# A change to a kernel

A Trainium2 kernel in Tile. Each change is traced through the code before it is run; then its result is given, and at the end why.

## The inputs

From the reference program:

~~~python
D_MODEL = 1024
BATCH = 1
SEQ = 512
DEPTH = 2
N_MIXERS = 3
MEM_LEN = 256
DA_HEADS = 8
DA_HEAD_DIM = 64
DA_QBLOCK = 128
ROPE_THETA = 10000.0
POOL_WINDOWS = (2, 4, 8, 16)
POOL_GROUPS = len(POOL_WINDOWS)
POOL_GROUP_DIM = D_MODEL // POOL_GROUPS
RET_HEADS = 4
RET_QK_DIM = D_MODEL // RET_HEADS
RET_V_DIM = 2 * RET_QK_DIM
RET_CHUNK = 128
XA_HEADS = 4
XA_HEAD_DIM = D_MODEL // XA_HEADS
D_FF = 2816
DEEPNORM_ALPHA = (2 * DEPTH) ** 0.25
DEEPNORM_BETA = (8 * DEPTH) ** -0.25
LN_EPS = 1e-5
N_DA = len(range(0, DEPTH, N_MIXERS))
N_POOL = len(range(1, DEPTH, N_MIXERS))
N_RET = len(range(2, DEPTH, N_MIXERS))
kernel_name = "hybrid_diffattn_pool_retention_deepnorm"
_drawn_inputs = setup_inputs
def setup_inputs(seed: int = 0) -> dict:
    key = jax.random.key(seed)
    ks = jax.random.split(key, 24)
    f32 = jnp.float32
    D, F = D_MODEL, D_FF
    nrm = lambda k, shape, std: jax.random.normal(k, shape, f32) * std
    x = nrm(ks[0], (BATCH, SEQ, D), 1.0)
    mem = nrm(ks[1], (BATCH, MEM_LEN, D), 1.0)
    offset = jax.random.randint(ks[2], (BATCH, 1), 0, 4096, dtype=jnp.int32)
    positions = (jnp.arange(SEQ, dtype=jnp.int32)[None, :] + offset).astype(jnp.int32)
    ffn_w_in = nrm(ks[3], (DEPTH, 2, D, 2 * F), D ** -0.5)
    ffn_w_out = nrm(ks[4], (DEPTH, 2, F, D), F ** -0.5 * DEEPNORM_BETA)
    ln_g = 1.0 + nrm(ks[5], (DEPTH, 4, D), 0.02)
    ln_b = nrm(ks[6], (DEPTH, 4, D), 0.02)
    da_w_qkv = nrm(ks[7], (N_DA, D, 3 * DA_HEADS * 2 * DA_HEAD_DIM), D ** -0.5)
    da_w_o = nrm(ks[8], (N_DA, DA_HEADS * 2 * DA_HEAD_DIM, D),
                 (DA_HEADS * 2 * DA_HEAD_DIM) ** -0.5 * DEEPNORM_BETA)
    da_lam_q = nrm(ks[9], (N_DA, 2, DA_HEAD_DIM), 0.1)
    da_lam_k = nrm(ks[10], (N_DA, 2, DA_HEAD_DIM), 0.1)
    da_subln_g = 1.0 + nrm(ks[11], (N_DA, 2 * DA_HEAD_DIM), 0.02)
    pool_w = nrm(ks[12], (N_POOL, POOL_GROUPS, POOL_GROUP_DIM, POOL_GROUP_DIM),
                 POOL_GROUP_DIM ** -0.5 * DEEPNORM_BETA)
    pool_b = nrm(ks[13], (N_POOL, POOL_GROUPS, POOL_GROUP_DIM), 0.02)
    pool_scale = 1.0 + nrm(ks[14], (N_POOL, D), 0.02)
    ret_w_qkvg = nrm(ks[15], (N_RET, D, 2 * RET_HEADS * RET_QK_DIM + 2 * RET_HEADS * RET_V_DIM),
                     D ** -0.5)
    ret_w_o = nrm(ks[16], (N_RET, RET_HEADS * RET_V_DIM, D),
                  (RET_HEADS * RET_V_DIM) ** -0.5 * DEEPNORM_BETA)
    xa_wq = nrm(ks[17], (DEPTH, D, D), D ** -0.5)
    xa_wkv = nrm(ks[18], (DEPTH, D, 2 * D), D ** -0.5)
    xa_wo = nrm(ks[19], (DEPTH, D, D), D ** -0.5 * DEEPNORM_BETA)
    return {"x": x, "mem": mem, "positions": positions,
            "ffn_w_in": ffn_w_in, "ffn_w_out": ffn_w_out, "ln_g": ln_g, "ln_b": ln_b,
            "da_w_qkv": da_w_qkv, "da_w_o": da_w_o, "da_lam_q": da_lam_q,
            "da_lam_k": da_lam_k, "da_subln_g": da_subln_g,
            "pool_w": pool_w, "pool_b": pool_b, "pool_scale": pool_scale,
            "ret_w_qkvg": ret_w_qkvg, "ret_w_o": ret_w_o,
            "xa_wq": xa_wq, "xa_wkv": xa_wkv, "xa_wo": xa_wo}
def setup_inputs(seed=0):
    import zlib
    import numpy as np
    out = dict(_drawn_inputs(seed))
    spreads = {}
    factors = {'da_lam_q': 8.0, 'da_subln_g': 23.537, 'pool_b': 4.029, 'pool_scale': 25.197}
    for name, (base, spread) in spreads.items():
        noise = np.random.default_rng([zlib.crc32(name.encode()), seed]).standard_normal(out[name].shape)
        drawn = base * np.exp(spread * noise) if base else spread * noise
        out[name] = __import__('jax').numpy.asarray(drawn.astype(out[name].dtype))
    for name, factor in factors.items():
        out[name] = (out[name] * factor).astype(out[name].dtype)
    return out
~~~

## The kernel

This version passes the check below. Parts that the changes do not touch are left out, as marked.

~~~python
import math
from contextlib import ExitStack, contextmanager, nullcontext
import numpy as np
import concourse.bass as bass
import concourse.tile as tile
from concourse import mybir
F32 = mybir.dt.float32
F32R = mybir.dt.float32r
I32 = mybir.dt.int32
AF = mybir.ActivationFunctionType
ALU = mybir.AluOpType
AX = mybir.AxisListType
PSUM = bass.MemoryType.PSUM
P = 128
D = 1024
S = 512
NT = S // P
KC = D // P
DFF = 2816
FC = DFF // P
DEPTH = 2
MEM = 256
ALPHA = (2 * DEPTH) ** 0.25
EPS = 1e-5
DA_H = 8
DA_DK = 64
XA_H = 4
WINDOWS = (2, 4, 8, 16)
LAM_INIT = 0.8 - 0.6 * math.exp(-0.3 * 0)
NEG = -float(2.0**100)
BAND = P + 16
V_FIRST, LEAD, GAP = 6, 6000, 900
W_SC, W_T, W_O, W_E = (1.1, 1.4, 1.8, 2.2), (0.5, 0.7, 0.9, 1.1), (0.4, 0.8, 0.6, 1.1), (0.6, 0.8)
LT, LO, LS = 2, 3, 4
HALVES = (slice(0, DA_DK), slice(DA_DK, P))
FFN_TURNS = (((0, 1, 2), ()), ((3, 4), (0, 1)), ((5, 6), (2, 3)), ((7, 8), (4, 5)), ((9, 10), (6, 7)))
FFN_LAST = (8, 9, 10)
GATES = {"xa": (1, 2)}
LAST = ((0, 0), (0, 1), (1, 0), (1, 1), (0, 2), (1, 2), (0, 3), (1, 3))
TURNS = ((1, 2), (0, 3))
APART, ROUND, LINE = 64, 512, 0
INV_FREQ_BITS = (
# ... lines 43 to 47 left out
def _two_pi_pieces():
    two_pi = 2.0 * math.pi
    pieces, rest = [], two_pi
    for bits in (11, 11, 11):
        e = math.floor(math.log2(abs(rest)))
        unit = 2.0 ** (e - bits + 1)
        c = math.floor(rest / unit) * unit
        pieces.append(c)
        rest -= c
    pieces.append(rest)
    return pieces
# ... lines 59 to 74 left out
WAIT = object()
def drain(units):
    for _ in units:
        pass
class Trunk:
    def __init__(self, tc, a, out, upto=8):
        self.tc, self.nc, self.a, self.out, self.upto = tc, tc.nc, a, out, upto
        self.side, self.late, self.gates = [], [], []
    def split(self, hi, lo, src):
        return (
            self.nc.scalar.copy(hi, src),
            self.nc.vector.tensor_sub(lo, src, hi.bitcast(F32)),
        )
    def split_scaled(self, hi, lo, src, scale):
        self.nc.scalar.activation(hi, src, AF.Copy, scale=scale)
        self.nc.vector.scalar_tensor_tensor(
            lo, src, scale, hi.bitcast(F32), ALU.mult, ALU.subtract
        )
    def act(self, tag, shape=(P, S), dtype=F32R):
        return self.phase[tag].tile(list(shape), dtype, tag=tag, name=tag, bufs=self.bufs[tag])
    def pair(self, tag, shape=(P, S)):
        return self.act(tag, shape), self.act(tag, shape)
    def pool(self, name, **k):
        return self.tc.tile_pool(name=name, bufs=1, reuse_waits="tile", **k)
    def pad(self, ctx, nbytes):
        if nbytes:
            pool = ctx.enter_context(self.pool("pad"))
            pool.tile([P, nbytes // 4], F32, tag="pad", name="pad")
    def to_x(self, ctx):
        self.pad(ctx, ROUND - APART)
    def to_w(self, ctx):
        self.pad(ctx, APART)
    @contextmanager
    def phase_pool(self, gain, spare, **bufs):
        self.gain, self.spare, self.bufs, self.phase = gain, spare, bufs, {}
        with ExitStack() as ctx:
            for t in bufs:
                if t == "_x":
                    self.to_x(ctx)
                else:
                    self.phase[t] = ctx.enter_context(self.pool(t))
            yield
    @contextmanager
    def stage_pools(self, w, raw, order):
        with ExitStack() as ctx:
            self.stage = {}
            for n in order:
                if n == order[0]:
                    self.to_w(ctx)
                if n == "mem":
                    self.to_x(ctx)
                self.stage[n] = ctx.enter_context(self.pool(n))
            self.banks = {n: ctx.enter_context(self.pool(n, space=PSUM)) for n in ("px", "py", "yz")}
            self.w_bufs, self.raw_bufs, self.aux_turn = w, raw, 0
            yield
    def raw_tile(self, shape, tag="raw"):
        return self.stage[tag].tile([P] + list(shape), F32, tag=tag, name=tag, bufs=self.raw_bufs[tag])
    def mm(self, name):
        return self.mmp.tile([P, S], F32, tag="mm", name=name)
    def aux(self, name, tag=None):
        if tag is None:
            tag = list(self.banks)[self.aux_turn % 3]
            self.aux_turn += 1
        return self.banks[tag].tile([P, S], F32, tag=tag, name=name, bufs=2)
    def small(self, tag, shape=(P, 2)):
        return self.smallp.tile(list(shape), F32, tag=tag, name=tag)
    def tmp(self, tag, shape=(P, S)):
        return self.act(tag, shape, F32)
    def mm3(self, out, w, x, start, stop, again=False):
        mm = self.nc.tensor.matmul
        mm(out, w[0], x[0], start=start, stop=False, skip_group_check=again)
        mm(out, w[0], x[1], start=False, stop=False, skip_group_check=again)
        self.last_mm = mm(out, w[1], x[0], start=False, stop=stop, skip_group_check=again)
        return 3 * max(107, out.shape[-1] * 0.42)
    def weave(self, main, side, gap, lead=0):
        self.clock, credit, weight = 0, -lead, 1.0
        for ns in main:
            self.clock += ns
            credit += ns
            while credit >= gap * weight:
                credit -= gap * weight
                weight = next(side, WAIT)
                if weight is WAIT:
                    credit, weight = 0, 1.0
                weight = weight or 1.0
        self.clock = float("inf")
        drain(side)
    def raw(self, shape, src):
        t = self.raw_tile(shape)
        self.nc.sync.dma_start(t, src)
        return t
    def raw_cols(self, w, c0, width=256):
        raw = self.raw_tile((8, 256))
        self.nc.sync.dma_start(
            raw[:, :, :width], w[:, c0 : c0 + width].rearrange("(k p) n -> p k n", p=P)
        )
        return raw
    def split_weights(self, hi, lo, src):
        if not self.gates:
            return self.split(hi, lo, src)
        gate = self.gates.pop(0)
        act, dve = self.turned if gate == NT and not self.late else self.ends[min(gate, NT - 1)]
        with self.tc.issue_after(act.ins):
            first = self.nc.scalar.copy(hi, src)
        with self.tc.issue_after(dve.ins):
            return first, self.nc.vector.tensor_sub(lo, src, hi.bitcast(F32))
    def hl(self, shape):
        return (
            self.stage["wh"].tile(shape, F32R, tag="wh", name="wh", bufs=self.w_bufs),
            self.stage["wl"].tile(shape, F32R, tag="wl", name="wl", bufs=self.w_bufs),
        )
    def load(self, shape, src, homes=None):
        t = homes.pop(0) if homes else self.raw_tile(shape)
        self.nc.sync.dma_start(t, src)
        return t
    def load_cols(self, w, c0, homes=None):
        cols = [w[:, c0 + j * P : c0 + (j + 1) * P] for j in range(2)]
        return [self.load([KC, P], c.rearrange("(k p) n -> p k n", p=P), homes) for c in cols]
    def load_wide(self, w, c0, homes=None):
        rows = [w[j * S : (j + 1) * S, c0 : c0 + 256] for j in range(2)]
        return [self.load([4, 256], r.rearrange("(k p) n -> p k n", p=P), homes) for r in rows]
    def halves(self, raw):
        w = self.hl(list(raw.shape))
        self.weight_splits.append(self.split_weights(w[0], w[1], raw))
        return w
    def halves_wide(self, raws):
        ws = [self.halves(raw) for raw in raws]
        return [(w[0][:, i], w[1][:, i]) for w in ws for i in range(4)]
    def cols(self, raw, j):
        w = self.hl([P, 8, P])
        self.split_weights(w[0], w[1], raw[:, :, j * P : (j + 1) * P])
        return w
    def raw_heads(self, w, c0):
        raw = self.raw_tile((2, KC, P))
        for j in range(2):
            c = c0 + j * P
            self.nc.sync.dma_start(raw[:, j], w[:, c : c + P].rearrange("(k p) n -> p k n", p=P))
        return raw
    def cols_rope(self, raw, j):
        nc = self.nc
        w = self.hl([P, 8, P])
        src = raw[:, j].rearrange("p k (m h q e) -> p (k m) q h e", m=2, h=2, q=2)
        hi, lo = (t.rearrange("p k (m q h e) -> p (k m) q h e", m=2, q=2, h=2) for t in w)
        nc.scalar.copy(hi, src)
        for q in range(2):
            nc.vector.tensor_sub(lo[:, :, q], src[:, :, q], hi[:, :, q].bitcast(F32))
        return w
    def wide(self, raw):
        got = []
        for j in range(0, 8, 4):
            t = self.hl([P, 4, 256])
            self.split_weights(t[0], t[1], raw[:, j : j + 4])
            got += [(t[0][:, i], t[1][:, i]) for i in range(4)]
        return got
    def rows(self, w, k0, kn, c0, homes=None):
        got = []
        for k in range(0, kn, 4):
            n = min(4, kn - k)
            r0 = (k0 + k) * P
            src = lambda j, n: w[r0 + j * P : r0 + (j + n) * P, c0 : c0 + S].rearrange(
                "(k p) n -> p k n", p=P
            )
            if self.raw_bufs["raw"] > 2:
                raws = [self.load([2, S], src(j, 2)) for j in range(0, n, 2)]
            else:
                raw = self.raw_tile((4, S))
                self.nc.sync.dma_start(raw[:, :n], src(0, n))
                raws = [raw[:, j : j + 2] for j in range(0, n, 2)]
            if homes:
                got += [home() for home in homes]
                for j, t in enumerate(got):
                    self.split(t[0], t[1], raws[j // 2][:, j % 2])
# ... lines 247 to 250 left out
    def xs(self, k, t0=0, t1=S):
        h, j = divmod(k, 4)
        return self.xh[h][:, j, t0:t1], self.xl[h][:, j, t0:t1]
    def project(self, out, w, parts=((0, S),)):
        for t0, t1 in parts:
            for k in range(KC):
                yield self.mm3(
                    out[:, t0:t1],
                    (w[0][:, k], w[1][:, k]),
                    self.xs(k, t0, t1),
                    start=k == 0,
                    stop=k == KC - 1,
                )
    def load_row(self, tag, row):
        if self.wide_gain:
            got = [self.tmp(tag, (P, D))]
        else:
            got = [self.tmp(tag) for _ in range(2)]
        n = D // len(got)
        for i, t in enumerate(got):
            src = row[None, i * n : (i + 1) * n]
            self.nc.sync.dma_start(t, src.to_broadcast([P, n]))
        return got
    def begin_ln(self, layer, i, scale):
        self.ln_scale, self.wide_gain = scale, self.gain[0] != "pooled"
        self.ln_gb = [
            self.load_row(tag, self.a[n][layer, i]) for tag, n in zip(self.gain, ("ln_g", "ln_b"))
        ]
        self.ends, self.adds, self.starts = [], {}, []
        self.ln_next = ("pool" if layer else "da", "xa", "ffn", "ffn")[i]
        self.next_gates = GATES.get(self.ln_next, ())
        self.ln_sums = [
            self.smallp.tile([P, 2], F32, tag=f"sums{t}", name="sums", bufs=1) for t in range(NT)
        ]
        self.last_ln = layer * 4 + i + 1 == self.upto
        self.make_xt = not self.last_ln and self.ln_next != "pool"
        if self.make_xt:
            self.new_xt()
    def ln_add(self, t, half, scale, ps):
        X = self.X[t][:, half * S : (half + 1) * S]
        self.adds[half, t] = self.nc.vector.scalar_tensor_tensor(
            X, X, scale, ps, ALU.mult, ALU.add, accum_out=self.ln_sums[t][:, half : half + 1]
        )
    def ln_token(self, t):
# ... lines 295 to 298 left out
        nc.vector.tensor_scalar(mean, s[:, 0:1], s[:, 1:2], -1.0 / D, ALU.add, ALU.mult)
        if self.last_ln or not self.wide_gain:
            cols = [slice(half * S, (half + 1) * S) for half in range(2)]
        else:
            cols = [slice(0, D)]
        if self.wide_gain:
            g, b = ([x[0][:, c] for c in cols] for x in (g, b))
        y = [X[:, c] for c in cols]
        if self.last_ln and t == NT - 1:
            y = [self.tmp(self.spare) for _ in range(2)]
# ... lines 309 to 313 left out
        nc.gpsimd.tensor_tensor(rstd, var, self.mhalf[:, 0:1], ALU.pow)
        for i, c in enumerate(cols):
            begin = nc.vector.scalar_tensor_tensor(y[i], X[:, c], mean, g[i], ALU.add, ALU.mult)
        for i, c in enumerate(cols):
            end = nc.vector.scalar_tensor_tensor(X[:, c], y[i], rstd, b[i], ALU.mult, ALU.add)
            if self.last_ln:
# ... lines 320 to 327 left out
    def summed(self, half, t, scale, ps):
        self.ln_add(t, half, scale, ps)
        if self.late and (half, t) in TURNS:
            self.turn_late(len(self.late) - 1)
        if half:
            self.ln_token(t)
    def turn_late(self, wait=0):
        while self.late[wait:]:
            t = self.late.pop(0)
            for half in range(2):
                self.turn(t, half)
    def new_xt(self):
        self.xh = [self.xtp.tile([P, 4, S], F32R, tag="xh", name="xh") for _ in range(2)]
        self.xl = [self.xtp.tile([P, 4, S], F32R, tag="xl", name="xl") for _ in range(2)]
        self.factors = self.factor_views()
    def turn(self, t, half, two_pass=None):
        pt = self.aux("pt", "px" if "ra" in self.stage else None).rearrange("p (c n) -> p c n", c=4)
        c0 = half * S
        with self.behind() if self.last_mm else nullcontext():
            self.transpose4(pt, [self.X[t][:, c0 + j * P : c0 + (j + 1) * P] for j in range(4)])
        o = slice(t * P, (t + 1) * P)
        if self.ln_next == "ffn":
            hi, lo = self.factors[half]
        else:
            hi, lo = self.xh[half], self.xl[half]
        self.turned = self.split(hi[:, :, o], lo[:, :, o], pt)
    def queue_behind(self, ins, first):
        info = mybir.DependencyInfo(mybir.DependencyClass.NoSync, mybir.DependencyReason.DATA)
        self.tc.add_manual_dep(ins.ins, first.ins.name, info, reason="queue_behind")
    def behind(self):
        return self.tc.issue_after(self.last_mm.ins)
    def transpose4(self, pt, blocks):
        for j, b in enumerate(blocks):
            self.nc.tensor.transpose(pt[:, j], b, self.ident)
    def to_tokens(self, parts, w, k0, kn, first, last, scale, homes=(None, None)):
        nc = self.nc
        ws = [None, None]
        for half, t in LAST if last else sorted(LAST):
            c, o = slice(half * S, (half + 1) * S), slice(t * P, (t + 1) * P)
            if t == 0:
                ws[half] = self.rows(w, k0, kn, half * S, homes[half])
            ps = self.mm("ps")
            for k in range(kn):
                h = parts[k]
                yield self.mm3(ps, (h[0][:, o], h[1][:, o]), ws[half][k], k == 0, k == kn - 1)
            if last:
                self.summed(half, t, scale if first else 1.0, ps)
            else:
                X = self.X[t][:, c]
# ... lines 377 to 379 left out
    def ffn(self, layer, j, ln, beside=None):
        w_in, w_out = self.a["ffn_w_in"][layer, j], self.a["ffn_w_out"][layer, j]
        self.seven_of, self.factors = {}, self.factor_tiles()
        def start(turn):
            ups, down = FFN_TURNS[turn]
            early = (2, 1, 1) if turn == 0 else (0, 0)
            got = [self.up(w_in, u, lane, early[lane]) for lane, u in enumerate(ups)]
            if down:
                got.append(self.down(down, w_out, 2.0 * ALPHA if down[0] == 0 else 1.0))
            for n, g in enumerate(got):
                next(g)
                if turn == n == 0 and self.load_rest:
                    self.load_rest.pop()()
            return got
        works = start(0)
# ... lines 395 to 407 left out
        next(second)
        n = len(FFN_TURNS)
        for turn in range(n):
            behind = turn == n - 1
            for step in range(1 if turn == 0 else 0, 9 if behind else 7):
# ... lines 413 to 418 left out
                if beside and step == turn + 2 == 2:
                    beside()
                for w in works[: None if not behind or step > 1 else -1]:
                    next(w, None)
            works = coming
        drain(works[0])
    def factor_views(self):
        views = [t.rearrange("p a (b n) -> p (a b) n", n=2 * P) for t in self.xh + self.xl]
        got = [v[:, i : i + 4] for v in views for i in (0, 4)]
        return list(zip(got[:4], got[4:]))
    def factor_tiles(self):
        new = lambda: [self.act("xe", (P, 4, 2 * P)) for _ in range(3)]
        return self.factor_views() + list(zip(new(), new()))
    def second_factors(self):
        nc, F, H = self.nc, self.factors, 2 * P
        s1, s2, a21, s3 = (self.tmp(f"b{i}", (P, 4, H)) for i in range(1, 5))
        def part(i, x, o=slice(0, H)):
            self.split(F[i][0][:, :, o], F[i][1][:, :, o], x)
        for t in (2, 3):
            o = slice(t % 2 * P, (t % 2 + 1) * P)
            pts = []
            for half in range(2):
                pt = self.aux("pt", (("py", "yz"), ("px", "py"))[t % 2][half])
                pt = pt.rearrange("p (c n) -> p c n", c=4)
                c0 = half * S
                with self.behind():
                    self.transpose4(pt, [self.X[t][:, c0 + j * P : c0 + (j + 1) * P] for j in range(4)])
                pts.append(pt)
            nc.scalar.copy(a21[:, :, o], pts[0])
# ... lines 448 to 451 left out
        raw = [self.tmp("hb", (P, 4, H)) for _ in range(2)]
# ... lines 453 to 464 left out
    def up(self, w, u, lane, early):
        nc, H = self.nc, 2 * P
        def source(row, col):
            c0 = (col - 1) * DFF + u * H
            return w[(row - 1) * S : row * S, c0 : c0 + H].rearrange("(k p) n -> p k n", p=P)
        def load(tag, *block):
            t = self.raw_tile((4, H), tag)
            nc.sync.dma_start(t, source(*block))
            return t
        def more(t, *block):
            nc.gpsimd.dma_start(t, source(*block), accum_op=ALU.add)
        def operand(raw):
            v = self.hl([P, 4, H])
            splits.append(self.split(v[0], v[1], raw))
            return v
        def product(ps, v, a, start=False):
            x = self.factors[a]
            for j in range(2):
                o = slice(j * P, (j + 1) * P)
                for k in range(4):
                    self.mm3(
                        ps[:, j], (v[0][:, k, o], v[1][:, k, o]), (x[0][:, k], x[1][:, k]),
                        start and j == k == 0, j == 1 and k == 3, True,
                    )
# ... lines 489 to 492 left out
        yz = "py" if third else "yz"
        ra = load("ra", 1, 1)
        rc = load("rc", 2, 1)
        yield
        v = operand(ra)
# ... lines 498 to 510 left out
        y = bank(self.aux("y", yz))
        product(y, v2 or operand(rc), 1, True)
        hr = self.tmp("hr", (P, 2, S))
        h1, h2 = hr[:, :, :H], hr[:, :, H:]
# ... lines 515 to 519 left out
        more(ra, 2, 2)
        rd = load("rc", 2, 2)
        p5 = sp()
        nc.scalar.copy(p5, z)
# ... lines 524 to 562 left out
    def down(self, pairs, w, scale):
        nc = self.nc
        r0 = pairs[0] * 2 * P
        rows = w[r0 : r0 + 4 * P].rearrange("(k c p) n -> p c k n", c=2, p=P)
        def load(i, c, half):
            t = self.tmp(f"b{i}", (P, 2, S))
            nc.sync.dma_start(t, rows[:, c - 1, :, (half - 1) * S : half * S])
            return t
        b11, b21, b12, b22 = load(1, 1, 1), load(2, 2, 1), load(3, 1, 2), load(4, 2, 2)
        yield
        hs = [self.seven_of[u] for u in pairs]
        def operand(raw):
            t = self.hl([P, 2, S])
            self.split(t[0], t[1], raw)
            return [(t[0][:, i], t[1][:, i]) for i in range(2)]
        def more(t, x):
            nc.vector.tensor_tensor(t, t, x, ALU.add)
        def product(ps, b, a, ws, start=False):
            o = slice(b * P, (b + 1) * P)
            for k in range(2):
                h, l = hs[k][a]
                self.mm3(ps, (h[:, o], l[:, o]), ws[k], start and k == 0, k == 1, not start)
        started = set()
        def add(ps, t, half):
            X = self.X[t][:, half * S : (half + 1) * S]
            by = 1.0 if (t, half) in started else scale
            started.add((t, half))
            op = ALU.subtract if half else ALU.add
            nc.vector.scalar_tensor_tensor(X, X, by, ps, ALU.mult, op)
        B = range(2)
# ... lines 593 to 636 left out
    def plain_down(self, w, layer, j, ln):
        tiles = [[self.raw_tile((2, S), t) for t in ("ra", "ra", "rc")]]
        tiles.append([self.tmp(t, (P, 2, S)) for t in ("b4", "b3", "b2")])
        for half in range(2):
            for t, u in zip(tiles[half], FFN_LAST):
                src = w[u * 2 * P : (u + 1) * 2 * P, half * S : (half + 1) * S]
                self.nc.sync.dma_start(t, src.rearrange("(c p) n -> p c n", p=P))
        yield
        if (layer, j) == (1, 0):
# ... lines 646 to 674 left out
    def rope_tables(self):
# ... lines 676 to 680 left out
        V = nc.vector
        V.tensor_copy(ang, pi32)
        V.tensor_scalar(ang, ang, self.rope[:, 0:1], None, ALU.mult)
        M = float(1.5 * 2**23)
        def rounded(dst, src, by):
            V.tensor_scalar(dst, src, float(np.float32(by)), M, ALU.mult, ALU.add)
            V.tensor_scalar(dst, dst, M, None, ALU.subtract)
        def less(m, c):
            V.scalar_tensor_tensor(r, m, -c, r, ALU.mult, ALU.add)
# ... lines 690 to 708 left out
    def lam(self):
# ... lines 710 to 715 left out
        d = self.ropep.tile([P, 2], F32, name="lam_d")
        nc.vector.tensor_reduce(d, lq, AX.X, ALU.add)
        nc.scalar.activation(d, d, AF.Exp)
        n = self.ropep.tile([P, 1], F32, name="nlam")
# ... lines 720 to 722 left out
    def da_values(self, h, vs):
        raw = self.raw_cols(self.a["da_w_qkv"][0], 2 * D + h * P)
        ws = self.wide(raw)
        for t in range(0, NT, 2):
            ps = self.mm("v").rearrange("p (t n) -> p t n", t=2)
            for i in range(2):
                o = (t + i) * P
                for k in range(KC):
                    yield self.mm3(ps[:, i], self.xs(k, o, o + P), ws[k], k == 0, k == KC - 1)
            self.turn_late()
            v = self.act("v", (P, 2, 2, 2, P))
# ... lines 734 to 736 left out
    def da_rope(self, ps):
        nc = self.nc
        t1, t2 = self.tmp("rt"), self.tmp("rt")
        nc.vector.stream_shuffle(t2, ps, [(i + 16) % 32 for i in range(32)])
        nc.vector.tensor_tensor(t1, ps, self.ropeC, ALU.mult)
        nc.gpsimd.tensor_tensor(t2, t2, self.ropeS, ALU.mult)
        nc.vector.tensor_tensor(t1, t1, t2, ALU.add)
        return t1
    def da_query(self, ps):
        nc, t = self.nc, self.da_rope(ps)
        got = [self.act("qk") for m in range(2)]
        scale = DA_DK**-0.5
        for m, q in enumerate(got):
            here, there = HALVES[m], HALVES[1 - m]
            nc.scalar.activation(q[here], t[here], AF.Copy, scale=scale)
            nc.vector.scalar_tensor_tensor(
                q[there], t[here], scale, q[here].bitcast(F32), ALU.mult, ALU.subtract
            )
        return got
    def da_key(self, ps):
        nc, t = self.nc, self.da_rope(ps)
        his, los = [self.act("qk") for m in range(2)], self.low_keys[len(self.heads) % 2]
        for m in range(2):
            here, there = HALVES[m], HALVES[1 - m]
            hi, lo = his[m], los[m]
            nc.scalar.copy(hi[here], t[here])
            nc.vector.tensor_sub(lo[here], t[here], hi[here].bitcast(F32))
            nc.scalar.copy(hi[there], hi[here].bitcast(F32))
        return his, los
# ... lines 766 to 787 left out
    def da_turn(self, st, i):
        pt = self.aux("pt").rearrange("p (c n) -> p c n", c=NT)
        p = st.pop(("p", i))
        self.transpose4(pt, [p[:, j * P : (j + 1) * P] for j in range(i + 1)])
        a = self.pair("a", (P, NT, P))
        self.split(a[0][:, : i + 1], a[1][:, : i + 1], pt[:, : i + 1])
        st["a", i] = a
    def da_out(self, st, i):
# ... lines 796 to 798 left out
        if i % 2 == 0:
            st["po"] = self.aux("po").rearrange("p (i s e) -> p i s e", i=2, s=2)
        a, o, po, mm = st.pop(("a", i)), st["o"], st["po"], nc.tensor.matmul
        for j in range(i + 1):
            v = st["v"][j][:, st["h"] % 2]
# ... lines 804 to 823 left out
    def da_scale(self, st):
        o, f = st["o"], st["f"]
        for i in range(NT):
            self.nc.scalar.activation(o[:, i], o[:, i], AF.Copy, scale=f[:, i : i + 1])
    def da_turn_out(self, st):
        pt, o = self.aux("pt"), st.pop("o")
        self.transpose4(pt.rearrange("p (c n) -> p c n", c=NT), [o[:, i] for i in range(NT)])
        hi, lo = self.pair("oT")
        self.split_scaled(hi, lo, pt, self.subg)
        return hi, lo
    def da_main(self):
        w, w_o = self.a["da_w_qkv"][0], self.a["da_w_o"][0]
        for n in range(0, DA_H, 2):
            vs = []
            if n < V_FIRST:
                yield from self.da_values(n, vs)
            rq, rk = self.raw_heads(w, n * P), self.raw_heads(w, D + n * P)
            for h in range(n, n + 2):
                q = self.mm("q")
                yield from self.project(q, self.cols_rope(rq, h % 2))
                q = self.da_query(q)
                k = self.mm("k")
                yield from self.project(k, self.cols_rope(rk, h % 2))
                k = self.da_key(k)
                sm = self.small("sd", (P, NT, 2))
# ... lines 849 to 852 left out
    def da_side(self):
        n = DA_H * NT
        for s in range(n + LS + 2):
            h, i = divmod(s, NT)
            if s < n:
                while h >= len(self.heads) or self.clock < self.heads[h][0] + LEAD:
                    yield WAIT
                self.da_scores(self.heads[h][1], i)
# ... lines 861 to 866 left out
            if 0 <= s - LO < n:
                while len(self.heads[h][1]["v"]) < NT:
                    yield WAIT
                self.da_out(self.heads[h][1], i)
# ... lines 871 to 879 left out
    def diff_attention(self, layer, ln):
        self.nlam = self.lam()
        self.low_keys = [self.pair("low") for i in range(2)]
        for pair in self.low_keys:
            for m, t in enumerate(pair):
                self.nc.gpsimd.memset(t[HALVES[1 - m]].bitcast(F32), 0.0)
        self.heads, self.oT = [], [None] * DA_H
        self.weave(self.da_main(), self.da_side(), GAP)
        self.begin_ln(layer, ln, 1.0)
        home = lambda tag: lambda: self.pair(tag)
        homes = [[home("qk")] * 4, [home("low"), home("low"), home("p"), home("p")]]
        drain(self.to_tokens(self.oT[4:], self.a["da_w_o"][0], 4, 4, False, True, ALPHA, homes))
    def pool_bands(self):
        nc, L = self.nc, self.layerp
        braw = self.tmp("hb", (P, 4, 2, BAND))
        nc.sync.dma_start(braw, self.a["band"])
        self.bandh, self.bandf = (L.tile([P, 4, BAND], F32R, name=n) for n in ("bandh", "bandf"))
        self.bandl = L.tile([P, 4, 16], F32R, name="bandl")
        nc.scalar.copy(self.bandh, braw[:, :, 0])
        nc.scalar.copy(self.bandf, braw[:, :, 1])
        nc.vector.tensor_sub(
            self.bandl, braw[:, :, 1, :16], self.bandf[:, :, :16].bitcast(F32)
        )
    def pool_weights(self):
        nc = self.nc
        w = self.a["pool_w"][0].rearrange("g k n -> (g k) n")
        rows = self.a["pool_b"].rearrange("l g c -> l (g c)")
        sc, self.shift = self.tmp("ps", (P, D)), self.tmp("ps", (P, D))
        nc.sync.dma_start(sc, self.a["pool_scale"].to_broadcast([P, D]))
        nc.sync.dma_start(self.shift, rows.to_broadcast([P, D]))
        nc.gpsimd.tensor_tensor(self.shift, self.shift, sc, ALU.mult)
        nc.gpsimd.tensor_scalar(self.shift, self.shift, 1.0 / ALPHA, None, ALU.mult)
        self.pool_w = self.load_wide(w, 0)
        for half, t in enumerate(self.pool_w):
            for g in range(2):
                r = t[:, 2 * g : 2 * g + 2]
                c0 = half * S + g * 256
                f = sc[:, None, c0 : c0 + 256].to_broadcast([P, 2, 256])
                nc.gpsimd.tensor_tensor(r, r, f, ALU.mult)
    def pool_mixer(self, layer, ln):
        nc = self.nc
        bandh, bandf, bandl = self.bandh, self.bandf, self.bandl
        self.new_xt()
        xs = [[], []]
        for t in range(NT):
            for half in range(2):
                j = 2 * (t % 2) + half
                x = self.xh[t // 2][:, j], self.xl[t // 2][:, j]
                self.split(x[0], x[1], self.X[t][:, half * S : (half + 1) * S])
                xs[half].append(x)
        pooled = []
        mm = nc.tensor.matmul
        yield
        self.pool_weights()
        for t in range(NT):
            nc.gpsimd.tensor_tensor(self.X[t], self.X[t], self.shift, ALU.add)
        for c in range(KC):
            g = c // 2
            half, o = c // 4, slice((c % 4) * P, (c % 4 + 1) * P)
            pp = self.aux("pp")
            with self.behind():
                for t in range(NT):
                    xh, xl = (x[:, o] for x in xs[half][t])
                    n = BAND if t < NT - 1 else P
                    out = pp[:, t * P : t * P + n]
                    m = (bandf if t == 0 else bandh)[:, g, :n]
                    mm(out, xh, m, start=t == 0, stop=False, skip_group_check=True)
                    if t == 0:
                        m0 = bandl[:, g]
                        mm(out[:, :16], xh, m0, start=False, stop=False, skip_group_check=True)
                    mm(out, xl, m, start=False, stop=t == NT - 1, skip_group_check=True)
            q = self.pair("pooled")
            self.split(q[0], q[1], pp)
            pooled.append(q)
            yield
        wg = self.halves_wide(self.pool_w)
        self.begin_ln(layer, ln, 1.0)
        for t in range(NT):
            o = slice(t * P, (t + 1) * P)
            for half in range(2):
                ps = self.aux("ps")
                for j in range(2):
                    g = half * 2 + j
                    for k in range(2):
                        q = pooled[2 * g + k]
                        self.mm3(
                            ps[:, j * 256 : (j + 1) * 256],
                            (q[0][:, o], q[1][:, o]),
                            wg[2 * g + k],
                            k == j == 0,
                            k == 1 and j == 1,
                            True,
                        )
                self.ln_add(t, half, ALPHA, ps)
                yield
            self.turn_late()
            self.ln_token(t)
    def turn_memory(self, tag):
        nc = self.nc
        src = self.a["mem"][0].rearrange("(m p) (h d) -> p m h d", p=P, h=2)
        raw = [[self.tmp(tag) for h in range(2)] for m in range(2)]
        for m in range(2):
            for h in range(2):
                nc.sync.dma_start(raw[m][h], src[:, m, h])
        self.memT = []
        for c in range(0, KC, 2):
            pt = self.aux("pt").rearrange("p (c m n) -> p c m n", c=2, m=2)
            for i in range(2):
                for m in range(2):
                    o = (c + i) % 4 * P
                    self.nc.tensor.transpose(pt[:, i, m], raw[m][c // 4][:, o : o + P], self.ident)
            t = self.mem_tile(c)
            self.split(t[:, 0], t[:, 1], pt.rearrange("p c m n -> p c (m n)"))
        self.stage["mem"].tile([P, (480 - LINE) // 4], F32, name="mempad")
    def mem_tile(self, c):
        t = self.stage["mem"].tile([P, 2, 2, MEM], F32R, name=f"mem{c}")
        self.memT += [(t[:, 0, i], t[:, 1, i]) for i in range(2)]
        self.mem_tiles.append(t)
        return t
    def keep_memory(self):
        self.kept = []
        for i, t in enumerate(self.mem_tiles):
            d = self.dramp.tile([P, 2, 2, MEM], F32, name=f"kept{i}")
            self.nc.sync.dma_start(d, t.bitcast(F32))
            self.kept.append(d)
    def load_memory(self):
        self.memT, self.mem_tiles = [], []
        for i, d in enumerate(self.kept):
            self.nc.gpsimd.dma_start(self.mem_tile(2 * i), d)
    def xa_kv(self, w, h, ahead=None):
        nc = self.nc
        rk, rv = ahead or (self.load_cols(w, h * 256), None)
        ps = self.mm("pk").rearrange("p (c n) -> p c n", c=2)
        for j in range(2):
            wk = self.halves(rk[j])
            for k in range(KC):
                yield self.mm3(
                    ps[:, j], (wk[0][:, k], wk[1][:, k]), self.memT[k], k == 0, k == KC - 1
                )
        kv = lambda: tuple(
            self.kvp.tile([P, 2, MEM], F32R, tag="kv", name="kv", bufs=8) for _ in range(2)
        )
        kt = kv()
        self.turn_late()
        self.split(kt[0], kt[1], ps)
        wv = self.halves_wide(rv or self.load_wide(w, D + h * 256))
        ps = self.mm("pv").rearrange("p (m n) -> p m n", m=2)
        for m in range(2):
            o = slice(m * P, (m + 1) * P)
            for k in range(KC):
                mt = self.memT[k]
                yield self.mm3(ps[:, m], (mt[0][:, o], mt[1][:, o]), wv[k], k == 0, k == KC - 1)
        v = kv()
        self.split(v[0], v[1], ps)
        return kt, v
    def xa_head(self, qs, kt, v):
        nc = self.nc
        pT = [self.pair("pT") for _ in range(2)]
        ps = []
        for tt in range(0, NT, 2):
            sc = self.aux("xs").rearrange("p (t n) -> p t n", t=2)
            for i in range(2):
                o = slice((tt + i) * P, (tt + i + 1) * P)
                for c in range(2):
                    q = qs[c]
                    self.mm3(
                        sc[:, i], (q[0][:, o], q[1][:, o]), (kt[0][:, c], kt[1][:, c]), c == 0, c == 1
                    )
            mx, sm, rc = self.small("mx"), self.small("sm"), self.small("rx")
            nc.vector.tensor_reduce(mx, sc, AX.X, ALU.max, negate=True)
            p = self.tmp("p", (P, 2, MEM))
            for i in range(2):
# ... lines 1052 to 1069 left out
        for c in range(2):
# ... lines 1071 to 1077 left out
            yield
    def early_kv(self, layer, heads, ahead):
        for h in range(heads):
            self.kv.append((yield from self.xa_kv(self.a["xa_wkv"][layer], h, ahead)))
            ahead = None
    def xa_main(self, layer):
        wq, wkv = self.a["xa_wq"][layer], self.a["xa_wkv"][layer]
        early = len(self.kv)
        for h in range(XA_H):
            if h >= len(self.kv):
                self.kv.append((yield from self.xa_kv(wkv, h)))
            kt, v = self.kv[h]
            qs = []
            ws = [self.halves(lo) for lo in self.load_cols(wq, h * 256)]
            ps = [self.mm("xq") for c in range(2)]
            for p in ((0, 2 * P), (2 * P, S)) if self.late else ((0, S),):
                for c in range(2):
                    yield from self.project(ps[c], ws[c], (p,))
                    self.turn_late(1 - c)
            for c in range(2):
                q = self.pair("q")
                self.split_scaled(q[0], q[1], ps[c], (D // XA_H) ** -0.5)
                qs.append(q)
            self.heads.append((self.clock, (qs, kt, v)))
            if 0 < early and h + early < XA_H:
                self.kv.append((yield from self.xa_kv(wkv, h + early)))
        yield from self.to_tokens(self.oT, self.a["xa_wo"][layer], 0, 4, True, False, ALPHA)
    def xa_side(self):
        for h in range(XA_H):
            while h >= len(self.heads) or self.clock < self.heads[h][0] + 3000:
                yield WAIT
            yield from self.xa_head(*self.heads[h][1])
    def cross_attention(self, layer, ln):
        bufs = dict(q=8, oT=10, gb=2)
        if layer == 0:
            self.kv = []
            mem = self.side_pool("mem")
            with self.xa_pools(4, ("wh", "wl", "raw")):
                self.stage["mem"] = mem
                with self.phase_pool(("gb", "gb"), "p", pT=6, p=4, kv=8, _x=0, **bufs):
                    self.kvp = self.phase["kv"]
                    self.mem_tiles = []
                    with self.tc.high_priority():
                        self.turn_memory("p")
                    self.xa(layer, ln)
            self.close_side()
        else:
            with self.later, self.phase_pool(("gb", "gb"), "p", pT=6, p=4, **bufs):
                self.xa(layer, ln)
    def xa(self, layer, ln):
        self.heads, self.oT = [], []
        self.weave(self.xa_main(layer), self.xa_side(), 2500)
        if layer == 0:
            self.keep_memory()
        self.begin_ln(layer, ln, 1.0)
        kv = lambda: tuple(self.kvp.tile([P, S], F32R, tag="kv", name="kv", bufs=8) for _ in range(2))
        homes = [[lambda: self.pair("q")] * 4, [kv] * 4]
        drain(self.to_tokens(self.oT[4:], self.a["xa_wo"][layer], 4, 4, False, True, ALPHA, homes))
    def run(self):
        tc, nc, a = self.tc, self.nc, self.a
        with ExitStack() as ctx:
            pool = lambda name, bufs, **k: ctx.enter_context(tc.tile_pool(name=name, bufs=bufs, **k))
            self.constp = pool("const", 1)
            self.tokp = pool("tok", 1)
# ... lines 1142 to 1147 left out
            c = lambda shape, name, dt=F32: self.constp.tile(shape, dt, name=name)
            self.X = [self.tokp.tile([P, D], F32, name=f"X{t}") for t in range(NT)]
            load_x = lambda t: nc.sync.dma_start(self.X[t], a["x"][0, t * P : (t + 1) * P, :])
            self.ident = c([P, P], "ident")
            nc.sync.dma_start(self.ident, a["ident"])
            load_x(0)
            load_x(1)
            self.load_rest = [lambda: (load_x(2), load_x(3))]
            self.mhalf = c([P, NT], "mhalf")
            nc.gpsimd.memset(self.mhalf, -0.5)
            self.new_xt()
            self.last_mm = self.begins = None
            self.late, self.ln_next = list(range(NT)), "ffn"
            stages = (self.ffn_first, self.mixer, self.cross_attention, self.ffn_second)
            for i in range(self.upto):
                layer, ln = divmod(i, 4)
                stages[ln](layer, ln)
    def side_pool(self, name):
        self.side.append(self.pool(name, side="right"))
        return self.side[-1].__enter__()
    def close_side(self):
        self.side.pop().__exit__(None, None, None)
    def ffn_pools(self):
        return self.stage_pools(4, dict(ra=4, rc=3), ("wh", "wl", "ra", "rc"))
    def da_pools(self):
        return self.stage_pools(5, dict(raw=2), ("wh", "wl", "raw"))
    def xa_pools(self, raw, order):
        return self.stage_pools(5, dict(raw=raw), order)
    def ffn_phase(self, **more):
        bufs = dict(b1=1, b3=1, b2=1, b4=1, _x=0, xe=6, hb=4, sp=4, ha=4, sr=1, hr=3)
        return self.phase_pool(("hr", "sr"), "sp", **bufs, **more)
    def ffn_first(self, layer, ln):
        with self.ffn_pools():
            if layer == 0:
                self.ropep = self.side_pool("rope")
                with self.ffn_phase():
                    self.ffn(layer, 0, ln, self.da_constants)
            else:
                self.layerp = self.side_pool("pool")
                with self.ffn_phase():
                    self.ffn(layer, 0, ln)
    def ffn_second(self, layer, ln):
        with self.ffn_pools(), self.ffn_phase():
            self.ffn(layer, 1, ln)
    def mixer(self, layer, ln):
        if layer == 0:
            bufs = dict(low=4, rt=2, a=4, p=4, o=1, qk=8, _x=0, v=4, oT=11)
            with self.da_pools(), self.phase_pool(("v", "v"), "rt", **bufs):
                self.diff_attention(layer, ln)
            self.close_side()
        else:
            w, before = self.a["xa_wkv"][layer], (self.adds, self.starts)
            self.later = ExitStack()
            self.later.enter_context(self.xa_pools(5, ("wl", "raw", "mem", "wh")))
            self.kvp = self.later.enter_context(self.pool("kv"))
            with self.phase_pool(("pooled", "pooled"), "sq", ps=2, pooled=20, sq=1):
                with self.tc.high_priority():
                    last = self.raw_tile((4, 256))
                    keys = self.load_cols(w, 0, [self.raw_tile((KC, P)) for j in range(2)])
                    self.load_memory()
                    ahead = keys, self.load_wide(w, D, [self.raw_tile((4, 256)), last])
                side = self.pool_mixer(layer, ln)
                next(side)
                self.kv, self.weight_splits = [], []
                self.weave(self.early_kv(layer, 2, ahead), side, 900, 10000)
            self.hold(*before)
            self.close_side()
    def hold(self, adds, starts):
        splits = self.weight_splits
        self.queue_behind(adds[1, 0], splits[1][1])
        self.queue_behind(starts[0][0], splits[1][0])
    def da_constants(self):
        nc, a = self.nc, self.a
        c = lambda shape, name, dt=F32: self.ropep.tile(shape, dt, name=name)
        self.rope = c([P, 2], "rope")
        nc.sync.dma_start(self.rope, a["rope"])
        self.ropeC, self.ropeS = c([P, S], "ropeC"), c([P, S], "ropeS")
        self.rope_tables()
        m = self.tmp("sp", (P, P))
        nc.sync.dma_start(m, a["mask"])
        self.maskr, self.identr = (c([P, P], n, mybir.dt.bfloat16) for n in ("maskr", "identr"))
        nc.vector.tensor_copy(self.maskr, m)
        nc.vector.tensor_copy(self.identr, self.ident)
        self.subg = c([P, 1], "subg")
        nc.sync.dma_start(self.subg, a["da_subln_g"].rearrange("a p -> p a"))
        nc.vector.tensor_scalar(self.subg, self.subg, 1.0 - LAM_INIT, None, ALU.mult)
_INS = [
    "x", "mem", "positions", "ffn_w_in", "ffn_w_out", "ln_g", "ln_b", "da_w_qkv", "da_w_o",
    "da_lam_q", "da_lam_k", "da_subln_g", "pool_w", "pool_b", "pool_scale",
    "xa_wq", "xa_wkv", "xa_wo",
]
def kernel(**inputs):
# ... lines 1240 to 1245 left out
    for name, a in given.items():
        a = np.ascontiguousarray(a)
        arrays[f"in_{name}_dram"] = a
        aps[name] = nc.dram_tensor(
            f"in_{name}_dram", a.shape, mybir.dt.from_np(a.dtype), kind="ExternalInput"
        ).ap()
    out = nc.dram_tensor("out_0_dram", (1, S, D), F32, kind="ExternalOutput").ap()
    with tile.TileContext(nc) as tc:
        Trunk(tc, aps, out[0]).run()
    r = _run(nc, [arrays], core_ids=[0])
    return r.results[0]["out_0_dram"]
~~~

## The check

Each version is built for the chip and then run in the instruction-level simulator with its race detector on. The run must end, and the outputs must be finite and agree with the reference within bounds. A version can fail by a data race, a semaphore race, a deadlock, NaN or inf, wrong values, a read of memory that it has not written, or a refusal by the build. The simulator fills memory that was never written with NaN and refuses most reads of bytes that still belong to an earlier tile. Tile gives a tile its slot at its first write; tiles of one tag take their slots in the order in which the code first writes them, while other ready work may be reordered; a deadlock over slots is found when the kernel is built.

## Change 1, to the kernel above

~~~diff
--- before.py
+++ after.py
@@ -183,16 +183,18 @@
             self.stage["wh"].tile(shape, F32R, tag="wh", name="wh", bufs=self.w_bufs),
             self.stage["wl"].tile(shape, F32R, tag="wl", name="wl", bufs=self.w_bufs),
         )
-    def load(self, shape, src, homes=None):
-        t = homes.pop(0) if homes else self.raw_tile(shape)
+    def load(self, shape, src, tag=None):
+        tag = tag or self.raw_order[self.raw_turn % len(self.raw_order)]
+        self.raw_turn += 1
+        t = self.raw_tile(shape, tag)
         self.nc.sync.dma_start(t, src)
         return t
-    def load_cols(self, w, c0, homes=None):
+    def load_cols(self, w, c0, tag=None):
         cols = [w[:, c0 + j * P : c0 + (j + 1) * P] for j in range(2)]
-        return [self.load([KC, P], c.rearrange("(k p) n -> p k n", p=P), homes) for c in cols]
-    def load_wide(self, w, c0, homes=None):
+        return [self.load([KC, P], c.rearrange("(k p) n -> p k n", p=P), tag) for c in cols]
+    def load_wide(self, w, c0, tag=None):
         rows = [w[j * S : (j + 1) * S, c0 : c0 + 256] for j in range(2)]
-        return [self.load([4, 256], r.rearrange("(k p) n -> p k n", p=P), homes) for r in rows]
+        return [self.load([4, 256], r.rearrange("(k p) n -> p k n", p=P), tag) for r in rows]
     def halves(self, raw):
         w = self.hl(list(raw.shape))
         self.weight_splits.append(self.split_weights(w[0], w[1], raw))
@@ -909,7 +911,7 @@
         nc.sync.dma_start(self.shift, rows.to_broadcast([P, D]))
         nc.gpsimd.tensor_tensor(self.shift, self.shift, sc, ALU.mult)
         nc.gpsimd.tensor_scalar(self.shift, self.shift, 1.0 / ALPHA, None, ALU.mult)
-        self.pool_w = self.load_wide(w, 0)
+        self.pool_w = self.load_wide(w, 0, "rawe")
         for half, t in enumerate(self.pool_w):
             for g in range(2):
                 r = t[:, 2 * g : 2 * g + 2]
@@ -953,6 +955,7 @@
             pooled.append(q)
             yield
         wg = self.halves_wide(self.pool_w)
+        self.raw_order = ["raw"] * 3 + ["rawe"] * 2
         self.begin_ln(layer, ln, 1.0)
         for t in range(NT):
             o = slice(t * P, (t + 1) * P)
@@ -1008,7 +1011,7 @@
             self.nc.gpsimd.dma_start(self.mem_tile(2 * i), d)
     def xa_kv(self, w, h, ahead=None):
         nc = self.nc
-        rk, rv = ahead or (self.load_cols(w, h * 256), None)
+        rk = ahead or self.load_cols(w, h * 256)
         ps = self.mm("pk").rearrange("p (c n) -> p c n", c=2)
         for j in range(2):
             wk = self.halves(rk[j])
@@ -1022,7 +1025,7 @@
         kt = kv()
         self.turn_late()
         self.split(kt[0], kt[1], ps)
-        wv = self.halves_wide(rv or self.load_wide(w, D + h * 256))
+        wv = self.halves_wide(self.load_wide(w, D + h * 256, "rawe" if ahead else None))
         ps = self.mm("pv").rearrange("p (m n) -> p m n", m=2)
         for m in range(2):
             o = slice(m * P, (m + 1) * P)
@@ -1112,7 +1115,7 @@
         if layer == 0:
             self.kv = []
             mem = self.side_pool("mem")
-            with self.xa_pools(4, ("wh", "wl", "raw")):
+            with self.xa_pools(("wh", "wl", "raw"), raw=4):
                 self.stage["mem"] = mem
                 with self.phase_pool(("gb", "gb"), "p", pT=6, p=4, kv=8, _x=0, **bufs):
                     self.kvp = self.phase["kv"]
@@ -1171,8 +1174,9 @@
         return self.stage_pools(4, dict(ra=4, rc=3), ("wh", "wl", "ra", "rc"))
     def da_pools(self):
         return self.stage_pools(5, dict(raw=2), ("wh", "wl", "raw"))
-    def xa_pools(self, raw, order):
-        return self.stage_pools(5, dict(raw=raw), order)
+    def xa_pools(self, order, **raw):
+        self.raw_order, self.raw_turn = ["raw"], 0
+        return self.stage_pools(5, raw, order)
     def ffn_phase(self, **more):
         bufs = dict(b1=1, b3=1, b2=1, b4=1, _x=0, xe=6, hb=4, sp=4, ha=4, sr=1, hr=3)
         return self.phase_pool(("hr", "sr"), "sp", **bufs, **more)
@@ -1198,14 +1202,12 @@
         else:
             w, before = self.a["xa_wkv"][layer], (self.adds, self.starts)
             self.later = ExitStack()
-            self.later.enter_context(self.xa_pools(5, ("wl", "raw", "mem", "wh")))
+            self.later.enter_context(self.xa_pools(("wl", "raw", "rawe", "mem", "wh"), raw=3, rawe=2))
             self.kvp = self.later.enter_context(self.pool("kv"))
             with self.phase_pool(("pooled", "pooled"), "sq", ps=2, pooled=20, sq=1):
                 with self.tc.high_priority():
-                    last = self.raw_tile((4, 256))
-                    keys = self.load_cols(w, 0, [self.raw_tile((KC, P)) for j in range(2)])
+                    ahead = self.load_cols(w, 0, "rawe")
                     self.load_memory()
-                    ahead = keys, self.load_wide(w, D, [self.raw_tile((4, 256)), last])
                 side = self.pool_mixer(layer, ln)
                 next(side)
                 self.kv, self.weight_splits = [], []
~~~

### Trace

1. Hunks in order.
- `load`, `load_cols`, `load_wide`: `homes` is replaced by `tag`. Without a tag, the tag is `self.raw_order[self.raw_turn % len(self.raw_order)]`, and `raw_turn` rises on every load.
- `pool_weights`: `self.pool_w` goes to tag `rawe`.
- `pool_mixer`: after `wg`, `raw_order` becomes three `raw` and two `rawe`.
- `xa_kv`: `rk = ahead or ...`. The value weights are loaded here, under `rawe` for a head with `ahead` given and by the rotation otherwise.
- `cross_attention`, `xa_pools`: new signature, and `raw_order, raw_turn = ["raw"], 0`.
- `mixer`, layer 1: one pool of five raw slots becomes `raw=3, rawe=2`. Key weights go to `rawe`, and the value weights are no longer preloaded.

2. Are the new names defined before use? Both `xa_pools` calls set `raw_order` and `raw_turn` before returning the context. The other phases must not reach `Trunk.load`. `ffn` uses local `load` functions and `raw_tile` directly. The attention mixer opens `da_pools` with `raw=2`, so `if self.raw_bufs["raw"] > 2` sends `rows` to its `raw_tile` branch. In the layer-1 cross attention `raw_bufs["raw"]` is 3, so `rows` calls `self.load([2, S], src(j, 2))`, whose two arguments fit the new signature. `rows` is partly left out, but every printed call fits.

3. Arguments and shapes. `self.stage_pools(5, raw, order)` passes the dictionary `{"raw": 3, "rawe": 2}`. `stage_pools` opens a pool for each name in `order`, and `rawe` is there, so `self.stage["rawe"]` and `self.raw_bufs["rawe"]` both exist. The shapes are `[8,128]`, `[4,256]` and `[2,512]` fp32, each 4096 bytes per partition. Three and two slots make 20480 bytes, the same as five. `mem` and `wh` therefore keep their offsets, so space and alignment do not move.

4. Which old bytes does each new slot cover? Past the 64-byte pad, the FFN stage has `wh` at 0 to 16 KiB, `wl` at 16 to 32, `ra` at 32 to 48 and `rc` at 48 to 60. The new stage has `wl` at 0 to 20, `raw` at 20 to 32 and `rawe` at 32 to 40. The key weights now land over `ra` slots 0 and 1. Could a late reader of `ra` be overwritten? Tile tracks accesses and releases, and these pools use `reuse_waits="tile"`, so the load waits for the old tile's readers. No race follows from the new placement.

5. Could that wait close a cycle? `hold` calls `self.queue_behind(adds[1, 0], splits[1][1])` and `self.queue_behind(starts[0][0], splits[1][0])`. By the helper's name, the preceding FFN's add for half 1, token 0 goes behind the second key split. That split needs a key load, which needs `ra` slots 0 and 1 free. The last `ra` tiles are those of `plain_down`: `tiles = [[self.raw_tile((2, S), t) for t in ("ra", "ra", "rc")]]`, and they hold half 0. Half 1 lives in `b4`, `b3`, `b2`. The body of `plain_down` is partly left out. Half-0 weights must be consumed to form the half-0 sums, and `LAST` puts (0,0) and (0,1) before (1,0). The release of `ra` thus does not need `adds[1,0]`. The `ra` tiles are inputs to splits. No cycle shows in the printed lines.

6. Does `hold` still name the same splits? `weight_splits` is emptied before the weave. `xa_kv` for head 0 appends both key halves at indices 0 and 1 before the values and before any side step. `splits[1]` is still the second key split.

7. First trips of `rawe`, two slots. Key loads K0 and K1 fill both, `raw_turn` 2. Their splits are written at j=0 and j=1. `wv = self.halves_wide(self.load_wide(w, D + h * 256, "rawe" if ahead else None))` loads V0 and V1, `raw_turn` 4. They wait for K0 and K1, whose readers are the splits already emitted. `load_wide` writes both tiles before either is split, and two slots hold both. `early_kv` clears `ahead` only after the first `xa_kv` ends, so the tag test is true for head 0 and false for head 1.

8. When does `pool_w` enter? Each 256-column `mm3` yields 322.56. The lead is 10000 and the gap 900, and head 0 has 32 yields, 10322 in all. The first side step comes at yield 34, 10967, inside head 1. V0 and V1 have been split in code by then, so `pool_w` takes their slots as third pair. The body of `weave` is printed for these sums.

9. Middle trip: head 1 keys are loaded at `raw_turn` 4 with `raw_order == ["raw"]`, taking two of three `raw` slots. `pool_w` brings the turn to 8. At yield 48 the sum is 15483, so six side steps have run (c=0 to 5), and the order is still `["raw"]`. Head 1 values take the third `raw` slot and then the first, freed by a key split already emitted. Turn is 10.

10. Does `pool_w` hold `rawe` across a load that needs it? It is held from `pool_weights` to `halves_wide(self.pool_w)`. `raw_order` gains `rawe` only on the line after that. No code between allocates a `rawe` tile. The gpsimd multiplies change the tile in place before the splits read it, and Tile sees those accesses.

11. Last trips: turn 10 modulo 5 gives index 0. `load_cols(wq, 0)` uses `raw, raw`; the next pair is `raw, rawe`; then `rawe, raw`. Every pair is at most two tiles of a tag and is consumed by splits before the next pair in code. `rows` also loads two and then splits. Each tag has at least two slots, so no pair can block itself. Gated splits wait on `ends` of the layer norm, whose printed tiles come from the `pooled` and `sq` pools and not from `raw` or `rawe`. No slot cycle arises.

12. Layer 0: `raw=4` and order `["raw"]` always give tag `raw`, so only the counter is new. Layer 1 resets the counter when `xa_pools` is called.

13. DMA order. Loads stay on `nc.sync` and `load_memory` on gpsimd. The Trainium skill says that DMAs on one queue are not ordered by completion and that a completion semaphore is needed. Tile generates these semaphores for each reused tile, so V0 over K0 is safe without queue order.

14. Weighing: no fault was found. The riskiest new access is the key load over the FFN's `ra` slots combined with `hold`. It is closed by the half-0 contents of `tiles[0]` and the order in `LAST`, with the body of `plain_down` unseen. The second risk is the two-slot `rawe` chain of keys, values and pool weights, closed by each pair being split before the next is loaded. The arithmetic is unchanged. The forecast is a pass, with deadlock as the remaining risk.

Verdict before the run: it passes the check (chance of passing: 86 in 100).

### Result

The version passed the check.

## Why change 1 passed

A near version deadlocked:

~~~text
DeadlockException: Deadlock detected!
Tile rawe_15864 (needed by I-15865, InstDMACopy from kernel.py::190) is waiting for a slot of tag 'rawe' (without tag= or offset=, a tile's tag is its name) of pool 'rawe' (bufs=2); all of that tag's slots are held by rawe_15718, rawe_15720.
Tile raw_16428 (needed by I-16429, InstDMACopy from kernel.py::190) is waiting for a slot of tag 'raw' (without tag= or offset=, a tile's tag is its name) of pool 'raw' (bufs=3); all of that tag's slots are held by raw_16202, raw_16204, raw_16334.
If the tiles on a line above must be live at the same time, raise bufs= for their tag or give some of them another tag.
[cut]
~~~

From that version to this one:

~~~diff
--- before.py
+++ after.py
@@ -956,4 +956,5 @@
             yield
         wg = self.halves_wide(self.pool_w)
+        self.raw_order = ["raw"] * 3 + ["rawe"] * 2
         self.begin_ln(layer, ln, 1.0)
         for t in range(NT):
@@ -1011,5 +1012,5 @@
     def xa_kv(self, w, h, ahead=None):
         nc = self.nc
-        rk, rv = ahead or (self.load_cols(w, h * 256), None)
+        rk = ahead or self.load_cols(w, h * 256)
         ps = self.mm("pk").rearrange("p (c n) -> p c n", c=2)
         for j in range(2):
@@ -1025,5 +1026,5 @@
         self.turn_late()
         self.split(kt[0], kt[1], ps)
-        wv = self.halves_wide(rv or self.load_wide(w, D + h * 256))
+        wv = self.halves_wide(self.load_wide(w, D + h * 256, "rawe" if ahead else None))
         ps = self.mm("pv").rearrange("p (m n) -> p m n", m=2)
         for m in range(2):
@@ -1175,5 +1176,5 @@
         return self.stage_pools(5, dict(raw=2), ("wh", "wl", "raw"))
     def xa_pools(self, order, **raw):
-        self.raw_order, self.raw_turn = [t for t in raw for i in range(raw[t])], 0
+        self.raw_order, self.raw_turn = ["raw"], 0
         return self.stage_pools(5, raw, order)
     def ffn_phase(self, **more):
@@ -1206,7 +1207,6 @@
             with self.phase_pool(("pooled", "pooled"), "sq", ps=2, pooled=20, sq=1):
                 with self.tc.high_priority():
-                    keys = self.load_cols(w, 0, "rawe")
+                    ahead = self.load_cols(w, 0, "rawe")
                     self.load_memory()
-                    ahead = keys, self.load_wide(w, D, "rawe")
                 side = self.pool_mixer(layer, ln)
                 next(side)
~~~

The fragile place is head 1's value load, made while `pool_w` holds both `rawe` slots. By then 48 key and value yields have run, 15483 ns. Six side steps are done, so `self.load_wide(w, 0, "rawe")` has run but `wg = self.halves_wide(self.pool_w)` has not.

In the near version the rotation was raw, raw, raw, rawe, rawe from the start. Loads 0 to 7 were head 0 keys and values, head 1 keys and `pool_w`. Loads 8 and 9, head 1's values, fell on indices 3 and 4, both `rawe`. They needed slots that only the `wg` splits free. Those splits stand later in code and need `wh` and `wl` tiles, which are first written in code order, behind head 1's value splits. That closes the cycle; the order rule is the stated rule of Tile.

The message shows `rawe_15864` waiting on `rawe_15718` and `rawe_15720`. Likely these are head 1's first value tile and the two `pool_w` tiles: counting printed tiles and instructions from one to the other gives exactly 15864. The `raw_16428` line is likely a later consequence.

Here `["raw"], 0` sends head 1's values to `raw`, and `self.raw_order = ["raw"] * 3 + ["rawe"] * 2` comes only after the `wg` splits are written. Whether removing the value preload was also needed was not run.

On a chip. No chip run of this version is shown, and a pass in the simulator leaves that open.

The trace in hindsight. The forecast was right. Steps 9 and 10 decided it: head 1's values stay in `raw`, and `rawe` joins the rotation only after `pool_w` is split. The counts 322.56, 10967, 15483, six side steps and turn 10 recount correctly.

Step 11 is false in "whose printed tiles come from the `pooled` and `sq` pools": `ln_sums` come from `smallp`, and `new_xt` uses `xtp`. Its conclusion about `raw` and `rawe` stands.

Step 14 ranked the `ra` reuse above the `rawe` chain; the near run shows the chain was the place that breaks. Step 5 rested on the left-out body of `plain_down`, and step 11 on partly left-out `rows` and `ln_token`. The build's success settles that neither makes a slot cycle.

To carry over. When one slot pool is split into two tags fed by a rotation, number the loads in woven code order and check that none falls on a tag whose slots are all held by tiles that are split only later in code, into `wh` and `wl` tiles that come behind the load's own splits.
